# A change to a kernel

A Trainium2 kernel in Tile. Each change is traced through the code before it is run; then its result is given, and at the end why.

## The inputs

From the reference program:

~~~python
D_MODEL = 1024
BATCH = 1
SEQ = 256
DEPTH = 1
EPS = 1e-6
CONV_WIDTH = 4
MIX_WIDTH = 2 * D_MODEL
ATT_HEAD_DIM = 64
ATT_WIDTH = MIX_WIDTH // 4
ATT_HEADS = ATT_WIDTH // ATT_HEAD_DIM
Q_BLOCK = 128
SSD_HEAD_DIM = 64
SSD_WIDTH = MIX_WIDTH // 2
SSD_HEADS = SSD_WIDTH // SSD_HEAD_DIM
SSD_GROUPS = 2
SSD_STATE = 128
SSD_CHUNK = 128
SSD_CONV_DIM = SSD_WIDTH + 2 * SSD_GROUPS * SSD_STATE
DT_MIN = 0.001
DT_MAX = 0.1
LRU_WIDTH = MIX_WIDTH // 4
LRU_BLOCKS = 8
LRU_BLOCK_DIM = LRU_WIDTH // LRU_BLOCKS
LRU_C = 8.0
IN_SIZES = (ATT_WIDTH, ATT_WIDTH, ATT_WIDTH, ATT_WIDTH, ATT_HEADS,
            SSD_WIDTH, SSD_CONV_DIM, SSD_HEADS,
            LRU_WIDTH, LRU_WIDTH)
D_IN = sum(IN_SIZES)
DEPTH_2 = 2
MIX_WIDTH_2 = D_MODEL // 2
RET_HEAD_DIM = 128
RET_HEADS = MIX_WIDTH_2 // RET_HEAD_DIM
RET_CHUNK = 128
ROPE_BASE = 10000.0
RWKV_HEAD_DIM = 64
RWKV_HEADS = MIX_WIDTH_2 // RWKV_HEAD_DIM
DECAY_LORA = 64
AAA_LORA = 64
GATE_LORA = 128
CONV_WIDTH_2 = 3
N_GROUPS = 4
def setup_inputs(seed=0):
    out = dict(first_inputs(seed))
    for name, value in second_inputs(seed + 1).items():
        if name != "x":
            out[name + "_2"] = value
    return out
def setup_inputs(seed=0):
    import zlib
    import numpy as np
    out = dict(_drawn_inputs(seed))
    spreads = {}
    factors = {'q_norm_g': 7.177,
     'k_norm_g': 8.0,
     'ssd_conv_b': 2.712,
     'lru_b_a': 8.0,
     'lru_b_x': 8.0,
     'norm1_g_2': 4.027,
     'norm2_g_2': 4.43,
     'final_norm_g_2': 25.321,
     'b_ada_2': 3.425,
     'b_gate_2': 8.0,
     'ret_gn_g_2': 31.384,
     'rwkv_w_lora_2': 2.986,
     'rwkv_k_k_2': 200.0,
     'rwkv_k_a_2': 5.444,
     'rwkv_gn_g_2': 200.0,
     'b_router_group_2': 31.305,
     'b_router_expert_2': 21.041,
     'rwkv_w0_2': 3.062}
    for name, (base, spread) in spreads.items():
        noise = np.random.default_rng([zlib.crc32(name.encode()), seed]).standard_normal(out[name].shape)
        drawn = base * np.exp(spread * noise) if base else spread * noise
        out[name] = jnp.asarray(drawn.astype(out[name].dtype))
    for name, factor in factors.items():
        out[name] = (out[name] * factor).astype(out[name].dtype)
    return out
~~~

## The kernel

This version passes the check below. Parts that the changes do not touch are left out, as marked.

~~~python
import math
from contextlib import ExitStack
import numpy as np
import concourse.bass as bass
import concourse.tile as tile
from concourse import mybir
from concourse._compat import with_exitstack
F = mybir.dt.float32
I32 = mybir.dt.int32
AF = mybir.ActivationFunctionType
OP = mybir.AluOpType
AX = mybir.AxisListType
PSUM = bass.MemoryType.PSUM
D = 1024
NEG = -1.0e30
def _cols(v):
    v = np.asarray(v)
    return np.ascontiguousarray(v.reshape(-1, 128).T)
def _chunk(w):
    kp, n = w.shape
    return w.reshape(kp // 128, 128, n).transpose(1, 0, 2).reshape(128, -1)
def _rows(v):
    return np.broadcast_to(np.asarray(v).reshape(1, -1), (128, np.asarray(v).size))
class _Pack:
    def __init__(self):
        self.parts, self.at, self.n = [], {}, 0
    def add(self, name, a):
        a = np.asarray(a, np.float32) if not isinstance(a, np.ndarray) else a
        assert a.shape[0] == 128 and a.dtype == np.float32, (name, a.shape, a.dtype)
        self.at[name] = (self.n, a.shape[1])
        self.parts.append(a)
        self.n += a.shape[1]
    def done(self):
        return np.ascontiguousarray(np.concatenate(self.parts, axis=1))
def _at_rows(pairs, n=128):
    a = np.zeros((128, pairs[0][1].shape[-1] if pairs[0][1].ndim > 1 else 1), np.float32)
    for r, v in pairs:
        v = v.reshape(-1, a.shape[1])
        a[r:r + v.shape[0]] = v
    return a
def _constants():
# ... lines 42 to 55 left out
    c.add("inv", np.tile(inv, 2).reshape(128, 1))
# ... lines 57 to 83 left out
def _layout(inp):
# ... lines 85 to 91 left out
    k.add("qg", np.tile(g("q_norm_g")[0], 2).reshape(128, 1))
    k.add("kg", np.tile(g("k_norm_g")[0], 2).reshape(128, 1))
# ... lines 94 to 128 left out
    for l in range(2):
        G = lambda n: np.asarray(inp[n + "_2"])[l]
# ... lines 131 to 167 left out
FR = mybir.dt.float32r
COLS, FCOLS = 52784, 10240
AHEAD = 16
BANKS = {"mm": 4, "sm": 2, "acc": 2}
class Act:
    def __init__(self, f, hi=None, lo=None, own=()):
        self.f, self.hi, self.lo, self.own = f, hi, lo, own
class Dry:
    shape = ()
    def __getattr__(self, name):
        return self
    def __call__(self, *a, **k):
        return self
    def __getitem__(self, k):
        return self
    def __iter__(self):
        return iter(())
    def __enter__(self):
        return self
    def __exit__(self, *a):
        return False
class Plan:
    CHUNK = 4096
    def __init__(self, *rooms):
        self.rooms, self.items, self.chunks, self.windows = rooms, [], [], []
    def settle(self, end):
        self.end = end
        for it in self.items + self.chunks:
            it[2] = end if it[2] is None else it[2]
        first = {}
        for turn in range(400):
            k = self.place(first)
            if k is None:
                self.early()
                return
            first[k] = first.get(k, 0) + 1
        raise MemoryError("no plan")
    def place(self, first):
        every = self.items + self.chunks
        at, self.placed = [0] * len(every), [{}, {}]
# ... lines 208 to 230 left out
        self.at = at
# ... lines 232 to 237 left out
        for c, (n, use, drop, _) in enumerate(self.chunks):
# ... lines 239 to 257 left out
class Memory:
    def __init__(self, plan, tiles=None, fetch=None):
        self.plan, self.tiles, self.fetch = plan, tiles, fetch
        self.now, self.made, self.started, self.live, self.rings, self.got = 0, 0, 0, {}, {}, 0
        self.step()
    def step(self):
        self.now += 1
        while self.tiles is not None and self.started < len(self.plan.starts) and self.plan.starts[self.started] <= self.now:
            part, at = self.plan.at[len(self.plan.items) + self.started]
            self.fetch(self.started, self.tiles[part][:, at:at + Plan.CHUNK])
            self.started += 1
    def new(self, *sh, p=128, part=0):
        n = math.prod(sh)
        self.step()
        if self.tiles is None:
            self.plan.items.append([-(-n // 8) * 8, self.now, None, part])
            t = Dry()
        else:
            a = self.plan.at[self.made]
            t = self.tiles[part][0:p, a:a + n]
            if len(sh) > 1:
                names = "abcde"[:len(sh)]
                t = t.rearrange(f"p ({' '.join(names)}) -> p {' '.join(names)}", **{names[i]: sh[i] for i in range(1, len(sh))})
        self.live[id(t)] = (t, self.made)
        self.made += 1
        return t
    def free(self, *ts):
        self.step()
        for t in ts:
            _, k = self.live.pop(id(t))
            if self.tiles is None:
                self.plan.items[k][2] = self.now
    def chunk(self):
        self.step()
        if self.tiles is None:
            self.plan.chunks.append([Plan.CHUNK, self.now, None, 0])
        self.got += 1
        return self.got - 1
    def drop(self, k):
        self.step()
        if self.tiles is None:
            self.plan.chunks[k][2] = self.now
    def turn(self, key, *sh, bufs=2, p=128, part=0):
        if (key, sh) not in self.rings:
            self.rings[key, sh] = [[self.new(*sh, p=p, part=part) for _ in range(bufs)], -1]
        r = self.rings[key, sh]
        r[1] = (r[1] + 1) % bufs
        return r[0][r[1]]
    def done(self, *keys):
        for k in [k for k in self.rings if k[0] in keys]:
            self.free(*self.rings.pop(k)[0])
class Kernel:
    def __init__(self, ctx, tc, ap, out, cat, pat):
        self.ctx, self.tc, self.nc = ctx, tc, tc.nc
        self.ap, self.out, self.cat = ap, out, cat
        self.pat, self.lat = pat
        self.csts = {}
    def C(self, name, i=0, n=None):
        for pack, at in self.cat.items():
            if name in at and pack in self.csts:
                o, w = at[name]
                return self.csts[pack][:, o + i:o + i + (w if n is None else n)]
        raise KeyError(name)
    def P(self, name, i=0, n=1):
        o, w = self.pat[name]
        return self.pk[:, o + i:o + i + n]
    def L(self, l, name, i=0, n=1):
        o, w = self.lat[name]
        return self.lk[l][:, o + i:o + i + n]
    def load(self, src, engine=None):
        t = self.m.new(src.shape[-1])
        (engine or self.nc.gpsimd).dma_start(t, src)
        return t
# ... lines 331 to 349 left out
    def start(self, n, t):
        key = self.keys[n]
        src = self.ap[key[0]]
        for i in key[1:]:
            src = src[i]
        parts = 4 if key[0] == "wed" and key[2] == 31 else 1
        n_ = Plan.CHUNK // parts
        for i in range(parts):
            self.nc.sync.dma_start(t[:, i * n_:(i + 1) * n_], src[:, i * n_:(i + 1) * n_])
        self.chunks[n] = t
    def get(self, *key, k=8, hold=False):
        self.drop()
        while self.keys[self.m.got][0] == "ada" and key[0] != "ada":
            self.ada(*self.keys[self.m.got][1:])
            self.drop()
        n = self.m.chunk()
        assert self.keys[n] == key, (self.keys[n], key)
        v = (Dry() if self.m.tiles is None else self.chunks.pop(n)).rearrange("p (k n) -> p k n", k=k)
        if hold:
            self.held[id(v)] = (v, n)
        else:
            self.cur = n
        return v
    def drop(self, v=None):
        if v is not None:
            self.m.drop(self.held.pop(id(v))[1])
        elif self.cur is not None:
            self.m.drop(self.cur)
            self.cur = None
    def run(self, plan, dry):
        nc, tc, ctx, ap = self.nc, self.tc, self.ctx, self.ap
        pool = lambda name, **k: Dry() if dry else ctx.enter_context(tc.tile_pool(name=name, **k))
        self.small = pool("small", bufs=2)
        self.ps = pool("ps", bufs=1, space=PSUM)
        self.keys, self.chunks, self.cur, self.held, self.side = self.order(), {}, None, {}, []
        self.pool = pool
        self.m = m = Memory(plan, None if dry else [pool("memory", bufs=1).tile([128, COLS - FCOLS], F, name="memory"), None], self.start)
# ... lines 387 to 392 left out
        self.csts["cst"] = self.load(ap["cst"], nc.sync)
        self.ident = self.C("ident")
        self.pk = self.load(ap["pk"], nc.sync)
        self.csts["cst1"] = self.load(ap["cst1"], nc.sync)
        self.wfd = self.load(ap["wfd"], nc.sync)
        self.prep()
        plan.begin = m.now
        self.block1()
        for l in range(2):
            self.front(l)
            self.moe(l)
        V, o, rs, s = nc.vector, self.o, self.inv_rms(), slice(512, D)
        V.tensor_scalar(o[:, 0], o[:, 0], rs[:, 0:1], None, op0=OP.mult)
        nc.scalar.activation(o[:, 1, 0:512], o[:, 1, 0:512], AF.Copy, scale=rs[:, 1:2])
# ... lines 407 to 409 left out
    def first(self):
        return self.tc.high_priority()
    def turn_part(self, spare):
        m = self.m
        m.step()
        if m.tiles is None:
            if spare:
                m.plan.windows.append([m.now + 1, None])
            elif m.plan.windows:
                m.plan.windows[-1][1] = m.now
            return
        if m.tiles[1] is not None:
            self.part.close()
        self.part = ExitStack()
        name = "spare" if spare else "parts"
        m.tiles[1] = self.part.enter_context(self.tc.tile_pool(name=name, bufs=1)).tile([128, FCOLS], F if spare else FR, name=name)
    @property
    def mm(self):
        return self.nc.tensor.matmul
    def psb(self, tag="sm", name="pst"):
        return self.ps.tile([128, 512], F, tag=tag, bufs=BANKS[tag], name=name)
    def split(self, f, n=4):
        hi, lo = self.m.new(n, 256, part=1), self.m.new(n, 256, part=1)
        for s in (slice(i, i + 4) for i in range(0, n, 4)):
            self.nc.scalar.activation(hi[:, s], f[:, s], AF.Copy)
            self.nc.vector.tensor_tensor(lo[:, s], f[:, s], hi[:, s].bitcast(F), op=OP.subtract)
        return Act(f, hi, lo, (hi, lo))
    def unit(self, src, a, n=1024):
        hi, lo = [self.m.turn(m, 1024, bufs=2, part=1)[:, 0:n].rearrange("p (a b) -> p a b", a=a) for m in ("whi", "wlo")]
        with self.first():
            self.nc.scalar.activation(hi, src, AF.Copy)
            self.nc.vector.tensor_tensor(lo, src, hi.bitcast(F), op=OP.subtract)
        self.flush()
        return hi, lo
    def mm3(self, jobs, left):
        for out, w, a, start, _ in jobs:
            for n in range(2):
                self.mm(out, *((w[0], a[n]) if left else (a[n], w[0])), start and n == 0, False)
        for out, w, a, _, stop in jobs:
            self.mm(out, *((w[1], a[0]) if left else (a[0], w[1])), False, stop)
    def fm_pair(self, w, act, m, K=8):
        p = self.psb("mm").rearrange("p (m t) -> p m t", m=2)
        u = None
        for i in range(2):
            if K == 8:
                u, o = self.unit(w[:, :, (m + i) * 128:(m + i + 1) * 128], 8), 0
            else:
                u, o = u or self.unit(w[:, :, m * 128:(m + 2) * 128], 4), i * 128
            self.mm3([(p[:, i, :], [v[:, k, o:o + 128] for v in u], (act.hi[:, k, :], act.lo[:, k, :]), k == 0, k == K - 1) for k in range(K)], True)
        return p
    def tm(self, w, act):
        pp = [self.psb("mm") for _ in range(2)]
        ts = [slice(t * 128, (t + 1) * 128) for t in range(2)]
        for q in range(4):
            u = self.unit(w[:, 2 * q:2 * q + 2, :], 2)
            self.mm3([(pp[t], [v[:, k % 2, :] for v in u], (act.hi[:, k, ts[t]], act.lo[:, k, ts[t]]), k == 0, k == 7)
                      for t in range(2) for k in (2 * q, 2 * q + 1)], False)
        return pp
    def tm_out(self, w, act, accs, first, last):
        ts = [slice(t * 128, (t + 1) * 128) for t in range(2)]
        for k in range(4):
            u = self.unit(w[:, k:k + 1, :], 1)
            end = last and k == 3
            jobs = [(accs[t][h], [v[:, 0, h * 512:(h + 1) * 512] for v in u], (act.hi[:, k, ts[t]], act.lo[:, k, ts[t]]),
                     first and k == 0, end) for t in range(2) for h in range(2)]
            for some in (jobs[0:2], jobs[2:4]) if end else (jobs,):
                self.mm3(some, False)
    def rsqrt(self, out, in_, scale, eps, tmp):
        self.nc.vector.tensor_scalar(tmp, in_, scale, eps, op0=OP.mult, op1=OP.add)
        self.newton(out, tmp)
    def newton(self, out, v):
        V = self.nc.vector
        y = self.small.tile(list(out.shape), F, name="rsy")
        w = self.small.tile(list(out.shape), F, name="rsw")
        V.tensor_scalar(w.bitcast(I32), v.bitcast(I32), 1, None, op0=OP.logical_shift_right)
        V.tensor_scalar(y.bitcast(I32), w.bitcast(I32), -1, 0x5F3759DF, op0=OP.mult, op1=OP.add)
        V.tensor_scalar(v, v, -0.5, None, op0=OP.mult)
        for n in range(3):
            V.tensor_tensor(w, y, y, op=OP.mult)
            V.tensor_tensor(w, w, v, op=OP.mult)
            V.scalar_tensor_tensor(out if n == 2 else y, w, 1.5, y, op0=OP.add, op1=OP.mult)
    def squares(self, t, h):
        if (t, h) == (0, 0):
            self.ss = self.small.tile([128, 2, 2], F, name="ss")
        sq = self.m.turn("sq", 512)
        self.nc.scalar.activation(sq, self.x[:, t, h * 512:(h + 1) * 512], AF.Square, scale=D ** -0.5, accum_out=self.ss[:, t, h:h + 1])
    def add_x(self, accs, last=False):
        for t in range(2):
            for h in range(2):
                s = slice(h * 512, (h + 1) * 512)
                v = self.x[:, t, s]
                self.nc.vector.tensor_tensor(v, v, accs[t][h], op=OP.add)
                self.squares(t, h)
                if last and (t, h) != (1, 1):
                    self.nc.gpsimd.tensor_tensor(self.o[:, t, s], v, self.fg[:, s], op=OP.mult)
    def last_gain(self):
        self.fg = self.m.new(D)
        for h in range(2):
            p = self.psb("mm")
            for j in range(4):
                self.mm(p[:, j * 128:(j + 1) * 128], self.L(1, "fg", 4 * h + j).to_broadcast([128, 128]), self.ident, True, True)
            self.nc.scalar.activation(self.fg[:, h * 512:(h + 1) * 512], p, AF.Copy)
    def inv_rms(self):
        rs, v = [self.small.tile([128, 2], F, name=n) for n in ("rs", "ms")]
        self.nc.vector.scalar_tensor_tensor(v, self.ss[:, :, 0], 1e-6, self.ss[:, :, 1], op0=OP.add, op1=OP.add)
        self.newton(rs, v)
        self.m.done("sq")
        return rs
    def scale_x(self, xn, rs):
        self.nc.vector.tensor_scalar(xn[:, 0], self.x[:, 0], rs[:, 0:1], None, op0=OP.mult)
        self.nc.scalar.activation(xn[:, 1], self.x[:, 1], AF.Copy, scale=rs[:, 1:2])
    def flip(self, v, by8, use):
        for k in range(0, 8, 2):
            p = self.psb("mm").rearrange("p (k t) -> p k t", k=2)
            for t in range(2):
                for i in range(2):
                    self.nc.tensor.transpose(p[:, i, t * 128:(t + 1) * 128], v[:, t, k + i::8] if by8 else v[:, t, (k + i) * 128:(k + i + 1) * 128], self.ident)
            use(k, p)
    def norm_T(self, gain, shift=None):
        nc, m = self.nc, self.m
        V, A = nc.vector, nc.scalar
        xn = m.new(2, D)
        self.scale_x(xn, self.inv_rms())
        hi, lo = m.new(8, 256, part=1), m.new(8, 256, part=1)
        def on_act(out, in_, k):
            if shift is None:
                A.activation(out, in_, AF.Copy, scale=gain(k))
            else:
                A.activation(out, in_, AF.Identity, scale=gain(k), bias=shift(k))
        def on_dve(out, in_, k):
            V.tensor_scalar(out, in_, gain(k), 0.0 if shift is None else shift(k), op0=OP.mult, op1=OP.add)
        def use(k, p):
            f = m.turn("nf", 2, 256)
            for i in range(2):
                on_act(hi[:, k + i, :], p[:, i, :], k + i)
                on_dve(f[:, i], p[:, i, :], k + i)
            V.tensor_tensor(lo[:, k:k + 2], f, hi[:, k:k + 2].bitcast(F), op=OP.subtract)
        self.flip(xn, False, use)
        m.done("nf")
        m.free(xn)
        return Act(None, hi, lo, (hi, lo))
    @staticmethod
    def weave(chain, dense):
        for n in chain:
            for _ in range(1 if n is None else n):
                next(dense, None)
    def block1(self):
        nc, tc, ap, C, P = self.nc, self.tc, self.ap, self.C, self.P
        V, A, T = nc.vector, nc.scalar, nc.tensor
        mem = self.m
# ... lines 560 to 587 left out
        fac = self.small.tile([48, 1], F, name="fac")
        A.activation(fac, P("alog")[0:48], AF.Exp)
        V.tensor_scalar(val, sp, fac, -1.0, op0=OP.mult, op1=OP.mult)
        CS, RS = big(256), big(256)
# ... lines 592 to 595 left out
        ini = self.small.tile([48, 1], F, name="ini")
# ... lines 597 to 612 left out
        def conv(p, raw, out, j, wn, bn, nt):
            V.memset(raw[:, 0:3], 0.0)
            A.activation(raw[:, 3:259], p, AF.Copy)
            A.activation(out, p, AF.Identity, scale=P(wn, 3 * nt + j), bias=P(bn, j))
            for i in range(3):
                V.scalar_tensor_tensor(out, raw[:, i:i + 256], P(wn, i * nt + j), out, op0=OP.mult, op1=OP.add)
# ... lines 619 to 638 left out
        def silu(out, p):
            sg = e2("sg")
            A.activation(sg, p, AF.Sigmoid)
            V.tensor_tensor(out, sg, p, op=OP.mult)
        def turned(which, gcol, sc, qn):
            for t in range(2):
                p = self.psb().rearrange("p (j t) -> p j t", j=4)
                for j in range(4):
                    T.transpose(p[:, j, :], qn[t][:, j * 128:(j + 1) * 128], self.ident)
                V.tensor_scalar(qkv[which][:, :, t * 128:(t + 1) * 128], p, P(gcol), sc, op0=OP.mult, op1=OP.mult)
        def proj():
            last = None
            for which, gcol, sc in ((4, "qg", 0.125), (5, "kg", 1.0)):
# ... lines 652 to 654 left out
                for t in range(2):
                    qs, sq = e2("qs", bufs=4), e2("sq")
                    qn.append(qs)
                    st8 = self.small.tile([128, 8], F, name="st8")
                    tm8 = self.small.tile([128, 8], F, name="tm8")
# ... lines 660 to 680 left out
        def gates():
# ... lines 682 to 690 left out
            for g in range(2):
                w = self.get("w1", 8 + g)
                pp = self.tm(w, act)
                for t in range(2):
# ... lines 695 to 697 left out
                    s1_ = self.small.tile([128, 1], F, name="gss")
                    t1_ = self.small.tile([128, 1], F, name="gst")
# ... lines 700 to 724 left out
        def lru():
            nl = [self.small.tile([128, 4], F, name=f"nl{i}", bufs=1) for i in range(6)]
# ... lines 727 to 761 left out
        def ssd():
# ... lines 763 to 767 left out
            CB = big(4, 128)
# ... lines 769 to 800 left out
            for g in range(2):
                pys = [self.psb("acc", name="pys") for _ in range(2)]
                for e4 in range(2):
                    h0 = 8 * g + 4 * e4
                    R = e2("Rm", 4, 256)
# ... lines 806 to 825 left out
        def attention():
# ... lines 827 to 831 left out
            for t in range(2):
                n, S = t + 1, 128 * (t + 1)
                for jj in range(2):
                    lg, PT = e2("lg", 4, 256)[:, :, 0:S], e2("PT", 4, 2, 128)
                    mx = self.small.tile([128, 4], F, name="mx")
                    sm = self.small.tile([128, 4], F, name="sm")
                    for u in range(2):
                        r = slice(64 * u, 64 * u + 64)
                        p = self.psb().rearrange("p (a s) -> p a s", a=2)
                        for i in range(2):
# ... lines 842 to 851 left out
                    for h0 in range(0, 4, 4 // n):
                        p = self.psb()
                        pv = p.rearrange("p (h s q) -> p h s q", h=4 // n, s=n)
                        for i in range(4 // n):
                            for s in range(n):
                                T.transpose(pv[:, i, s, :], lg[:, h0 + i, s * 128:(s + 1) * 128], self.ident)
                        if h0:
                            V.tensor_copy(PT[:, h0:h0 + 4 // n, 0:n, :], pv)
# ... lines 860 to 873 left out
        for _ in d:
# ... lines 875 to 878 left out
        for _ in d:
# ... lines 880 to 882 left out
        accs = [[self.psb("mm", name="po") for _ in range(2)] for _ in range(2)]
# ... lines 884 to 887 left out
        V.tensor_tensor(ya, ya, z[2], op=OP.mult)
        ma = big()
        for h in range(2):
            p = self.psb().rearrange("p (j t) -> p j t", j=2)
            for i in range(2):
                for t in range(2):
                    T.transpose(p[:, i, t * 128:(t + 1) * 128], ya[:, t, (2 * h + i) * 128:(2 * h + i + 1) * 128], self.ident)
            A.activation(ma[:, 2 * h:2 * h + 2, :], p, AF.Copy)
        m = self.split(ma)
        self.tm_out(self.get("wo1", 3, k=4), m, accs, False, True)
        mem.free(ya, z[2], ma, *m.own)
        mem.done("whi", "wlo")
        mem.free(tok, self.pk, self.csts.pop("cst1"))
        self.add_x(accs)
    def prep(self):
        nc = self.nc
        self.lk, self.mod, self.rows = [], [], []
        for l in range(2):
            self.lk.append(self.load(self.ap["lk"][l], nc.sync))
            self.mod.append(self.m.new(48))
        self.sc = self.small.tile([128, 8], F, name="csil", bufs=1)
        nc.scalar.activation(self.sc, self.P("c", 0, 8), AF.Sigmoid)
        nc.vector.tensor_tensor(self.sc, self.sc, self.P("c", 0, 8), op=OP.mult)
        self.spread_c()
    def spread_c(self):
        self.cs40 = self.m.new(8, 40)
        self.nc.gpsimd.memset(self.cs40, 0.0)
        self.nc.gpsimd.tensor_copy(self.cs40[:, :, 8:9], self.sc[:, :, None])
    def rotary(self):
        nc = self.nc
        pos_f = self.m.new(256)
        pos = pos_f.bitcast(I32)
        nc.gpsimd.dma_start(pos, self.ap["pos"].to_broadcast([128, 256]))
        self.cosT = self.m.new(256)
        self.sinT = self.m.new(256)
        ang, n = self.m.new(256), self.m.new(256)
        G, A = nc.gpsimd, nc.scalar
        G.tensor_copy(ang, pos)
        G.tensor_scalar(ang, ang, self.C("inv"), None, op0=OP.mult)
        G.tensor_scalar(n, ang, 1.0 / (2.0 * math.pi), None, op0=OP.mult)
        G.tensor_scalar(n, n, 12582912.0, None, op0=OP.add)
        G.tensor_scalar(n, n, -12582912.0, None, op0=OP.add)
# ... lines 930 to 941 left out
        nc, V = self.nc, self.nc.vector
# ... lines 943 to 956 left out
    def columns(self):
# ... lines 958 to 961 left out
        for l in range(2):
            at = [n for n, r in enumerate(self.rows) if r[0] == l]
            if at:
                s = slice(4 * self.rows[at[0]][1], 4 * self.rows[at[-1]][1] + 4)
                o = self.mod[l][:, s].rearrange("p (i j) -> p i j", j=4)
                b = self.L(l, "bada", s.start, s.stop - s.start).rearrange("p (i j) -> p i j", j=4)
# ... lines 968 to 970 left out
    def flush(self, n=None):
        while self.side and n != 0:
            self.side.pop(0)()
            n = None if n is None else n - 1
    def gain_of(self, l, which):
        self.flush()
        s = self.small.tile([128, 8], F, name="gain")
        o = 24 * which
        self.nc.vector.scalar_tensor_tensor(s, self.mod[l][:, o + 8:o + 16], 1.0, self.L(l, "n1" if not which else "n2", 0, 8),
                                            op0=OP.add, op1=OP.mult)
        return (lambda k: s[:, k:k + 1]), (lambda k: self.mod[l][:, o + k:o + k + 1])
    def gate_b(self, l, which):
        self.flush()
        g = self.m.new(D)
        o = 16 if which == 0 else 40
        for h in range(2):
            p = self.psb()
            for j in range(4):
                k = o + 4 * h + j
                self.mm(p[:, j * 128:(j + 1) * 128], self.mod[l][:, k:k + 1].to_broadcast([128, 128]), self.ident, True, True)
            self.nc.scalar.activation(g[:, h * 512:(h + 1) * 512], p, AF.Copy)
        return g
    def front(self, l):
        nc, tc, ap, C, mem = self.nc, self.tc, self.ap, self.C, self.m
        V, A, T = nc.vector, nc.scalar, nc.tensor
        L = lambda n, i=0, k=1: self.L(l, n, i, k)
        big = lambda *sh: mem.new(*(sh or (4, 256)))
        e2 = lambda name, *sh, bufs=2: mem.turn(name, *(sh or (2, 256)), bufs=bufs)
        for n in ("cstf", "cstr"):
            self.csts[n] = self.load(ap[n])
        lora = self.load(ap["lora"][l])
        if l:
            self.spread_c()
        gain, shift = self.gain_of(l, 0)
        act = self.norm_T(gain, shift)
        ws = {}
        def w2(tile_):
            c = tile_ // 4
            if c not in ws:
                ws.clear()
                ws[c] = self.get("w2", l, c)
            return ws[c], tile_ % 4
        def mix(t0, out):
            w, m = w2(t0)
            p = self.fm_pair(w, act, m)
            raw, d = e2("raw", 2, 257), e2("shd")
            V.memset(raw[:, :, 0:1], 0.0)
            A.activation(raw[:, :, 1:257], p, AF.Copy)
            V.tensor_tensor(d, raw[:, :, 0:256], raw[:, :, 1:257], op=OP.subtract)
            mi = t0 if t0 < 2 else t0 - 2
            for i in range(2):
                V.scalar_tensor_tensor(out[:, i, :], d[:, i, :], L("mu", mi + i), raw[:, i, 1:257], op0=OP.mult, op1=OP.add)
# ... lines 1023 to 1035 left out
        def gate(wg, b, hf_, i, out):
            p = self.fm_pair(wg, act, i)
            for q in range(2):
                A.activation(out[:, q], p[:, q, :], AF.Sigmoid, bias=L("bg", 8 * b + 4 * hf_ + i + q))
# ... lines 1040 to 1101 left out
        for _ in d:
# ... lines 1103 to 1105 left out
        y, mg, g1, gb = ys["rwkv"], ys["merged"], ys["gate"], ys["res"]
# ... lines 1107 to 1119 left out
        accs = [[self.psb("mm", name="po") for _ in range(2)] for _ in range(2)]
# ... lines 1121 to 1130 left out
    def retention(self, l, w2, act, ys):
        nc, C, mem = self.nc, self.C, self.m
        V, A, T = nc.vector, nc.scalar, nc.tensor
# ... lines 1134 to 1152 left out
        w, _ = w2(36)
# ... lines 1154 to 1157 left out
        w, _ = w2(40)
# ... lines 1159 to 1164 left out
        po = [self.psb("acc", name="rpo") for _ in range(2)]
        for h in range(4):
            p = self.psb("mm")
# ... lines 1168 to 1180 left out
    def retained(self, l, ys, po, gr):
        nc, C, mem = self.nc, self.C, self.m
        V, A, T = nc.vector, nc.scalar, nc.tensor
# ... lines 1184 to 1187 left out
        for t in range(2):
            m4 = self.small.tile([128, 4], F, name="m4")
            v4_ = self.small.tile([128, 4], F, name="v4")
            t4 = self.small.tile([128, 4], F, name="t4")
# ... lines 1192 to 1205 left out
            p = self.psb("mm").rearrange("p (j t) -> p j t", j=2)
# ... lines 1207 to 1213 left out
    def rwkv(self, l, ys, lx, kx, rx, vx, lora):
        nc, C, mem = self.nc, self.C, self.m
        V, A, T = nc.vector, nc.scalar, nc.tensor
        L = lambda n, i=0, k=1: self.L(l, n, i, k)
# ... lines 1218 to 1245 left out
        KAP = math.exp(-0.5)
        Lc = big()
        one = C("one").to_broadcast([128, 128])
# ... lines 1249 to 1254 left out
        A.activation(kh, kh, AF.Exp, scale=-0.5)
        mid = self.small.tile([128, 4, 2, 1], F, name="mid")
        fin = self.small.tile([128, 4], F, name="fin")
# ... lines 1258 to 1260 left out
        V.tensor_tensor(L8, L8, mid8.to_broadcast([128, 8, 128]), op=OP.subtract)
        V.tensor_tensor(fin[:, :, None], Lc[:, :, 127:128], mid[:, :, 1, :], op=OP.add)
        A.activation(fin, fin, AF.Exp, scale=-KAP)
        V.tensor_tensor(sw, Lc, sw, op=OP.subtract)
        A.activation(sw, sw, AF.Exp, scale=-KAP)
        yield
        v4 = lambda t: t.rearrange("p j (c t) -> p j c t", c=2)
        V.tensor_tensor(kh, kh, kk, op=OP.mult)
        mem.free(kk)
        PR = big(4, 2, 2, 128)
        V.tensor_tensor(PR[:, :, :, 0, :], v4(sw), v4(kh), op=OP.mult)
        mem.free(sw)
        EB = big()
        A.activation(EB, Lc, AF.Exp, scale=KAP)
        A.activation(Lc, Lc, AF.Exp, scale=-KAP)
        V.tensor_tensor(kh, kh, aa, op=OP.mult)
        KB = big(4, 2, 2, 128)
# ... lines 1278 to 1281 left out
        nka = self.small.tile([128, 4], F, name="nka")
# ... lines 1283 to 1285 left out
        V.tensor_tensor(aa, aa, kx, op=OP.mult)
# ... lines 1287 to 1310 left out
        N = big(16, 128)
# ... lines 1312 to 1324 left out
        X = Xs[0]
        mem.free(N)
        S = big(4, 64)
        hs = lambda h: slice(h * 64, (h + 1) * 64)
        def scores(out, c, a, b, mask):
            for u in range(2):
                r = slice(64 * u, 64 * u + 64)
                p = self.psb().rearrange("p (j t) -> p j t", j=4)
                for j in range(4):
                    self.mm(p[:, j, :], KB[r, j, c, a, :], PR[r, j, c, b, :], True, True)
                V.tensor_tensor(out[:, u::2, :], p, C(mask)[:, None, :].to_broadcast([128, 4, 128]), op=OP.mult)
# ... lines 1336 to 1404 left out
        A.activation(rv, rv, AF.Exp, scale=-0.5)
        V.tensor_tensor(y, y, rv, op=OP.mult)
        for j in range(4):
            V.scalar_tensor_tensor(y[:, j], y[:, j], L("gn_g", j), bv[:, j], op0=OP.mult, op1=OP.add)
        V.tensor_tensor(y, y, gg, op=OP.mult)
        mem.free(sq, rv, gg, bv)
        yield
    def inverse(self, N, Xs):
        nc, mem, C = self.nc, self.m, self.C
        V, A, T = nc.vector, nc.scalar, nc.tensor
        big = lambda *sh: mem.new(*sh)
        DN = big(16, 32)
# ... lines 1417 to 1441 left out
        XD, XT = big(16, 32), big(16, 32)
        for dst, src in ((XD, Xb.rearrange("p i t -> p t i")), (XT, Xb)):
            W = mem.turn("W", 16, 2, 16)
# ... lines 1445 to 1452 left out
        X = big(16, 128)
        Xs.append(X)
        nc.gpsimd.memset(X, 0.0)
        bank = lambda: self.psb().rearrange("p (h j) -> p h j", h=16)
        p = bank()
        B1 = big(16, 32)
        for i in range(16):
            for b in range(4):
                r = slice(32 * b, 32 * b + 32)
                self.mm(p[r, i, :], DN[r, i, :], XT[r, i, :], True, True)
        A.activation(B1, p, AF.Copy)
        yield
        p, q = bank(), bank()
        for i in range(16):
            for b in range(4):
                r = slice(32 * b, 32 * b + 32)
                self.mm(p[r, i, :], B1[r, i, :], XD[r, i, :], True, True)
                self.mm(q[r, i, :], XD[r, i, :], B1[r, i, :], True, True)
        for b in range(4):
            r = slice(32 * b, 32 * b + 32)
            V.tensor_tensor(X[r, :, 32 * b:32 * b + 32], XD[r], p[r], op=OP.subtract)
        V.tensor_tensor(XT, XT, q, op=OP.subtract)
        mem.free(B1, XD, DN)
        XT2 = mem.new(16, 64, p=64)
        nc.gpsimd.memset(XT2[0:32, :, 32:64], 0.0)
        for b in range(2):
            V.tensor_copy(XT2[32 * b:32 * b + 32, :, 32 * b:32 * b + 32], XT[32 * b:32 * b + 32])
# ... lines 1480 to 1482 left out
        for i in range(16):
            for b in (0, 64):
                lo, hi = slice(b, b + 32), slice(b + 32, b + 64)
                self.mm(p[hi, i, :], N[lo, i, b + 32:b + 64], XT[lo, i, :], True, True)
        for b in (0, 64):
# ... lines 1488 to 1490 left out
        for i in range(16):
            for b in (0, 64):
                lo, hi = slice(b, b + 32), slice(b + 32, b + 64)
                self.mm(p[lo, i, :], B2[hi, i, :], X[hi, i, b + 32:b + 64], True, True)
            self.mm(q[32:64, i, :], X[32:64, i, 32:64], B2[32:64, i, :], True, True)
# ... lines 1496 to 1509 left out
            for i in range(8):
                self.mm(p[0:64, i, :], B3[64:128, 8 * g + i, :], X[64:128, 8 * g + i, 64:128], True, True)
            A.activation(X[0:64, 8 * g:8 * g + 8, 64:128], p[0:64], AF.Copy, scale=-1.0)
        mem.free(B3, XT2)
        yield
    def moe(self, l):
        nc, tc, ap, C, mem = self.nc, self.tc, self.ap, self.C, self.m
        V, A, T = nc.vector, nc.scalar, nc.tensor
        own = {}
        def sm(name, *sh):
            own[name] = mem.new(*sh)
            return own[name]
        def done(*keep):
            mem.free(*[own.pop(n) for n in list(own) if n not in keep])
        wrl = self.load(ap["wr"][l])
        wr = wrl.rearrange("p (j n) -> p j n", j=8)
        gain, shift = self.gain_of(l, 1)
        gb = self.gate_b(l, 1)
        zero = self.small.tile([128, 1], mybir.dt.bfloat16, name="zero")
        nc.gpsimd.memset(zero, 0.0)
        acc = [[self.psb(("acc", "sm")[h], name="acc") for h in range(2)] for _ in range(2)]
        for t in range(2):
            for h in range(2):
                self.mm(acc[t][h], zero.to_broadcast([128, 128]), zero.to_broadcast([128, 512]), True, False)
        p = self.psb("mm")
        for j in range(8):
            self.mm(p[:, 0:36], shift(j).to_broadcast([128, 128]), wr[:, j, :], j == 0, j == 7)
        br, wg_ = sm("br", 36), sm("wg_", 8, 36)
        V.tensor_tensor(br, p[:, 0:36], self.L(l, "br", 0, 36), op=OP.add)
        for j in range(8):
            V.tensor_scalar(wg_[:, j], wr[:, j], gain(j), None, op0=OP.mult)
        xT = mem.new(8, 256, part=1)
        self.flip(self.x, True, lambda k, p: [V.tensor_copy(xT[:, k], p[:, 0]), A.activation(xT[:, k + 1], p[:, 1], AF.Copy)])
        rs = self.inv_rms()
        p = self.psb("mm")
        for t in range(2):
            for j in range(8):
                self.mm(p[:, t * 36:t * 36 + 36], xT[:, j, t * 128:(t + 1) * 128], wg_[:, j, :], j == 0, j == 7)
# ... lines 1548 to 1553 left out
        def first_max(name, v, m, n):
            mx, eq, oh = sm(name + "m", m, 1), sm(name + "e", m, n), sm(name + "o", m, n)
            io = C("io9", 0, n)[:, None, :].to_broadcast([128, m, n])
            V.tensor_reduce(mx, v, axis=AX.X, op=OP.max)
            V.tensor_tensor(eq, v, mx.to_broadcast([128, m, n]), op=OP.is_equal)
            V.tensor_tensor(eq, eq, io, op=OP.mult)
            mi = sm(name + "i", m, 1)
            V.tensor_reduce(mi, eq, axis=AX.X, op=OP.min)
            V.tensor_tensor(oh, io, mi.to_broadcast([128, m, n]), op=OP.is_equal)
            return mx, oh
        m1, o1 = first_max("a", el, 8, 8)
        gm, og = first_max("g", gl, 2, 4)
        V.scalar_tensor_tensor(el, o1, NEG, el, op0=OP.mult, op1=OP.add)
        m2, o2 = first_max("b", el, 8, 8)
        both = sm("both", 8, 8)
        V.tensor_tensor(both, o1, o2, op=OP.add)
        og8 = og.rearrange("p t g -> p (t g)")[:, :, None].to_broadcast([128, 8, 8])
        asg, wgt = sm("asg", 2, 32), sm("wgt", 2, 32)
        by8 = lambda a: a.rearrange("p t (g e) -> p (t g) e", e=8)
        V.tensor_tensor(by8(asg), both, og8, op=OP.mult)
        one = C("one").to_broadcast([128, 128])
        p = self.psb("mm")
        self.mm(p[:, 0:64], C("strict"), asg.rearrange("p t e -> p (t e)"), True, False)
        self.mm(p[:, 32:64], one, asg[:, 0], False, True)
        count = self.psb("mm")[:, 0:32]
        self.mm(count, one, asg[:, 0], True, False)
        self.mm(count, one, asg[:, 1], False, True)
        pos = sm("pos", 2, 32)
        V.scalar_tensor_tensor(pos, p[:, 0:64].rearrange("p (t e) -> p t e", t=2), 1.0, asg, op0=OP.add, op1=OP.mult)
        ge, pg = sm("gx", 2, 4), sm("pg", 2, 1)
        V.tensor_tensor(ge, gl, gm.to_broadcast([128, 2, 4]), op=OP.subtract)
        A.activation(ge, ge, AF.Exp)
        V.tensor_reduce(pg, ge, axis=AX.X, op=OP.add)
        V.reciprocal(pg, pg)
        e2_, w1_, w2_ = [sm(n, 8, 1) for n in ("e2_", "w1_", "w2_")]
        V.tensor_tensor(e2_, m2, m1, op=OP.subtract)
        A.activation(e2_, e2_, AF.Exp)
        V.tensor_scalar(w1_, e2_, 1.0, None, op0=OP.add)
        V.reciprocal(w1_, w1_)
        V.tensor_tensor(w1_.rearrange("p (t g) o -> p t (g o)", t=2), w1_.rearrange("p (t g) o -> p t (g o)", t=2), pg.to_broadcast([128, 2, 4]), op=OP.mult)
        V.tensor_tensor(w2_, w1_, e2_, op=OP.mult)
        V.tensor_tensor(o1, o1, w1_.to_broadcast([128, 8, 8]), op=OP.mult)
        V.tensor_tensor(o2, o2, w2_.to_broadcast([128, 8, 8]), op=OP.mult)
        V.tensor_tensor(o1, o1, o2, op=OP.add)
        V.tensor_tensor(by8(wgt), o1, og8, op=OP.mult)
        done("wgt", "pos")
        mem.free(wrl)
        io = C("io32", 1, 32)[:, None, :].to_broadcast([128, 4, 32])
        S = mem.new(2, 4, 32)
        def places(g, t):
            V.tensor_tensor(S[:, t], io, pos[:, t, 4 * g:4 * g + 4, None].to_broadcast([128, 4, 32]), op=OP.is_equal)
        def group(g):
            for t in range(2):
                places(g, t)
                V.tensor_scalar(S[:, t], S[:, t], rs[:, t:t + 1], None, op0=OP.mult)
            XG = mem.turn("XG", 8, 128, bufs=1, part=1)
            for j in range(0, 8, 4):
                p = self.psb("mm").rearrange("p (j s) -> p j s", j=4)
# ... lines 1612 to 1620 left out
        def back(g):
            for t in range(2):
                places(g, t)
                V.tensor_tensor(S[:, t], S[:, t], wgt[:, t, 4 * g:4 * g + 4, None].to_broadcast([128, 4, 32]), op=OP.mult)
            SWT = mem.turn("SWT", 256, bufs=1)
            p = self.psb("mm")
            for t in range(2):
                T.transpose(p[:, t * 128:(t + 1) * 128], S[:, t].rearrange("p e s -> p (e s)"), self.ident)
            A.activation(SWT, p[:, 0:256], AF.Copy)
            return SWT
        nxt = group(0)
        over, cum, nov = sm("over", 32), sm("cum", 32), sm("nov", 1)
        V.tensor_scalar(over, count, 32.5, None, op0=OP.is_gt)
        V.tensor_tensor_scan(cum, C("one").to_broadcast([128, 32]), over, 0.0, op0=OP.mult, op1=OP.add)
        V.tensor_tensor(cum, cum, over, op=OP.mult)
        V.tensor_reduce(nov, over, axis=AX.X, op=OP.add)
        novi = sm("novi", 1).bitcast(I32)
        V.tensor_copy(novi, nov)
        wov = sm("wov", 2, 32)
        V.tensor_scalar(wov, pos, 32.5, None, op0=OP.is_gt)
        V.tensor_tensor(wov, wov, wgt, op=OP.mult)
        self.overflow(l, rs, acc, gain, shift, cum, novi, wov, gb)
        done("wgt", "pos")
        SWT = back(0)
        for e in range(32):
            g, q = divmod(e, 4)
            if q == 0:
                XG = nxt
                Y = mem.turn("Y", D, bufs=1, part=1)
            s, ps = slice(32 * q, 32 * q + 32), []
            for n in ("weg", "weu"):
                w = self.get(n, l, e)
                ps.append(self.psb("mm")[:, 0:128])
                for j in range(8):
                    for c in range(4):
                        self.mm(ps[-1][32 * c:32 * c + 32, :], XG[:, j, s], w[:, j, 128 * c:128 * c + 128], j == 0, j == 7)
            hid, h4 = mem.turn("hid", 4, 32, bufs=1), mem.turn("h4", 4, 32, bufs=1)
            hf = hid.rearrange("p j f -> p f j")
            pg, pu = [p.rearrange("p (f j) -> p f j", j=4) for p in ps]
            A.activation(hf, pg, AF.Sigmoid)
            V.tensor_tensor(hf, hf, pg, op=OP.mult)
            V.tensor_tensor(hf, hf, pu, op=OP.mult)
            V.transpose(h4.rearrange("p j s -> p (j s)"), hid.rearrange("p j f -> p (j f)"))
            if q == 3 and g < 7:
                nxt = group(g + 1)
            if (l, e) == (1, 30):
                self.last_gain()
            wd = self.get("wed", l, e, k=4)
            p = self.psb("mm")
            for j in range(4):
                for c in range(4):
                    self.mm(p[32 * c:32 * c + 32, 0:256], h4[:, j, :], wd[:, j, 256 * c:256 * c + 256], j == 0, j == 3)
            r = slice(32 * q, 32 * q + 32)
            for c in range(4):
                s = slice(256 * c, 256 * c + 256)
                V.tensor_tensor(Y[r, s], p[32 * c:32 * c + 32, 0:256], gb[32 * c:32 * c + 32, s], op=OP.mult)
            if q == 3:
                for t in range(2):
                    for h in range(2):
                        self.mm(acc[t][h], SWT[:, t * 128:(t + 1) * 128], Y[:, h * 512:(h + 1) * 512], False, e == 31)
                if g < 7:
                    SWT = back(g + 1)
        done()
        mem.free(gb, S)
        mem.done("SWT", "XG", "Y", "hid", "h4")
        if l == 0:
            self.turn_part(False)
        else:
            self.o = mem.new(2, D)
        self.add_x(acc, l == 1)
    def load_value(self, t, **k):
        return 0 if self.m.tiles is None else self.nc.values_load(t, **k)
    def overflow(self, l, rs, acc, gain, shift, cum, novi, wov, gb):
        nc, tc, ap, C, mem = self.nc, self.tc, self.ap, self.C, self.m
        V, A, T = nc.vector, nc.scalar, nc.tensor
        n = self.load_value(novi[0:1, 0:1], min_val=0, max_val=16)
        it = mem.new(1)
        V.memset(it, 0.0)
        sel, wc, ei, ef = [mem.new(k) for k in (32, 2, 1, 1)]
        eii = ei.bitcast(I32)
        tmp = mem.new(2, 32)
        with tc.If(n > 0):
            with tc.For_i(0, n, 1):
                V.tensor_scalar(it, it, 1.0, None, op0=OP.add)
                V.tensor_scalar(sel, cum, it, None, op0=OP.is_equal)
                V.tensor_tensor(tmp, wov, sel[:, None, :].to_broadcast([128, 2, 32]), op=OP.mult)
                V.tensor_reduce(wc, tmp, axis=AX.X, op=OP.add)
                V.tensor_tensor(tmp[:, 0], C("io32", 0, 32), sel, op=OP.mult)
                V.tensor_reduce(ef, tmp[:, 0], axis=AX.X, op=OP.add)
                V.tensor_copy(eii, ef)
                e = self.load_value(eii[0:1, 0:1], engines=[mybir.EngineType.SP], min_val=0, max_val=31)
                for t in range(2):
                    diag, wt = mem.new(128), mem.new(512, part=1)
                    V.tensor_scalar(diag, self.ident, rs[:, t:t + 1], None, op0=OP.mult)
                    pp = [self.psb("mm", name="ovp") for _ in range(2)]
                    for k in range(0, 8, 4):
                        p = self.psb("mm").rearrange("p (k t) -> p k t", k=4)
# ... lines 1718 to 1731 left out
                    p = self.psb("mm")
                    for j in range(4):
                        T.transpose(p[:, j * 128:(j + 1) * 128], hh[:, j::4], self.ident)
                    A.activation(hq.rearrange("p j t -> p (j t)"), p, AF.Copy)
                    mem.free(hh)
                    wt = mem.new(512, part=1)
                    pp = [self.psb("mm", name="ovp") for _ in range(2)]
# ... lines 1739 to 1744 left out
                    for h in range(2):
                        V.scalar_tensor_tensor(xt, pp[h], wc[:, t:t + 1], gb[:, h * 512:(h + 1) * 512], op0=OP.mult, op1=OP.mult)
                        self.mm(acc[t][h], self.ident, xt, False, False)
                    mem.free(xt)
        mem.free(it, sel, wc, ei, ef, tmp)
@with_exitstack
def tile_kernel(ctx: ExitStack, tc: tile.TileContext, ap, out, cat, pat):
    plan = Plan(COLS - FCOLS, FCOLS)
    k = Kernel(ctx, Dry(), ap, out, cat, pat)
    k.run(plan, True)
    plan.settle(k.m.now + 1)
    k = Kernel(ctx, tc, ap, out, cat, pat)
    k.run(plan, False)
    k.part.close()
def kernel(**inputs):
# ... lines 1760 to 1764 left out
    for name, a in arrays.items():
        feed[f"in_{name}_dram"] = a
        ap[name] = nc.dram_tensor(f"in_{name}_dram", a.shape, mybir.dt.from_np(a.dtype), kind="ExternalInput").ap()
    out = nc.dram_tensor("out_0_dram", (1, 256, D), F, kind="ExternalOutput").ap()
# ... lines 1769 to 1773 left out
~~~

## The check

Each version is built for the chip and then run in the instruction-level simulator with its race detector on. The run must end, and the outputs must be finite and agree with the reference within bounds. A version can fail by a data race, a semaphore race, a deadlock, NaN or inf, wrong values, a read of memory that it has not written, or a refusal by the build. The simulator fills memory that was never written with NaN and refuses most reads of bytes that still belong to an earlier tile. Tile gives a tile its slot at its first write; tiles of one tag take their slots in the order in which the code first writes them, while other ready work may be reordered; a deadlock over slots is found when the kernel is built.

## Change 1, to the kernel above

~~~diff
--- before.py
+++ after.py
@@ -426,6 +426,14 @@
     @property
     def mm(self):
         return self.nc.tensor.matmul
+    def fill(self, n):
+        now, zero, p = self.tc.cur_priority, self.zero, self.psb("mm")
+        if self.m.tiles is None:
+            return
+        self.tc.cur_priority = now + 2000
+        for _ in range(n):
+            self.mm(p, zero.to_broadcast([128, 128]), zero.to_broadcast([128, 512]), True, True)
+        self.tc.cur_priority = now
     def psb(self, tag="sm", name="pst"):
         return self.ps.tile([128, 512], F, tag=tag, bufs=BANKS[tag], name=name)
     def split(self, f, n=4):
@@ -908,6 +916,8 @@
         self.sc = self.small.tile([128, 8], F, name="csil", bufs=1)
         nc.scalar.activation(self.sc, self.P("c", 0, 8), AF.Sigmoid)
         nc.vector.tensor_tensor(self.sc, self.sc, self.P("c", 0, 8), op=OP.mult)
+        self.zero = self.small.tile([128, 1], mybir.dt.bfloat16, name="zero", bufs=1)
+        nc.gpsimd.memset(self.zero, 0.0)
         self.spread_c()
     def spread_c(self):
         self.cs40 = self.m.new(8, 40)
@@ -1001,6 +1011,7 @@
         lora = self.load(ap["lora"][l])
         if l:
             self.spread_c()
+        self.fill(32)
         gain, shift = self.gain_of(l, 0)
         act = self.norm_T(gain, shift)
         ws = {}
@@ -1525,8 +1536,7 @@
         wr = wrl.rearrange("p (j n) -> p j n", j=8)
         gain, shift = self.gain_of(l, 1)
         gb = self.gate_b(l, 1)
-        zero = self.small.tile([128, 1], mybir.dt.bfloat16, name="zero")
-        nc.gpsimd.memset(zero, 0.0)
+        zero = self.zero
         acc = [[self.psb(("acc", "sm")[h], name="acc") for h in range(2)] for _ in range(2)]
         for t in range(2):
             for h in range(2):
@@ -1647,6 +1657,8 @@
             if q == 0:
                 XG = nxt
                 Y = mem.turn("Y", D, bufs=1, part=1)
+                if g == 7:
+                    nc.gpsimd.memset(Y[96:128], 0.0)
             s, ps = slice(32 * q, 32 * q + 32), []
             for n in ("weg", "weu"):
                 w = self.get(n, l, e)
@@ -1671,17 +1683,36 @@
                 for c in range(4):
                     self.mm(p[32 * c:32 * c + 32, 0:256], h4[:, j, :], wd[:, j, 256 * c:256 * c + 256], j == 0, j == 3)
             r = slice(32 * q, 32 * q + 32)
+            if e == 31:
+                V.tensor_tensor(Y1, p[:, 0:256], gb1, op=OP.mult)
+                for t in range(2):
+                    for c in range(4):
+                        a = slice(32 * c, 32 * c + 32)
+                        self.mm(acc[t][c // 2][:, c % 2 * 256:c % 2 * 256 + 256], SWT1[a, t * 128:(t + 1) * 128], Y1[a], False, c % 2 == 1)
+                break
             for c in range(4):
                 s = slice(256 * c, 256 * c + 256)
                 V.tensor_tensor(Y[r, s], p[32 * c:32 * c + 32, 0:256], gb[32 * c:32 * c + 32, s], op=OP.mult)
-            if q == 3:
+            if q == 3 or e == 30:
                 for t in range(2):
                     for h in range(2):
-                        self.mm(acc[t][h], SWT[:, t * 128:(t + 1) * 128], Y[:, h * 512:(h + 1) * 512], False, e == 31)
-                if g < 7:
+                        self.mm(acc[t][h], SWT[:, t * 128:(t + 1) * 128], Y[:, h * 512:(h + 1) * 512], False, False)
+                if q == 3:
                     SWT = back(g + 1)
+                if e == 27:
+                    SWT1, Y1, gb1 = [mem.new(256) for _ in range(3)]
+                    for c in range(4):
+                        a = slice(32 * c, 32 * c + 32)
+                        nc.gpsimd.tensor_copy(gb1[a], gb[a, 256 * c:256 * c + 256])
+                    for t in range(2):
+                        V.tensor_tensor(S[:, t], io, pos[:, t, 31:32, None].to_broadcast([128, 4, 32]), op=OP.is_equal)
+                        V.tensor_tensor(S[:, t], S[:, t], wgt[:, t, 31:32, None].to_broadcast([128, 4, 32]), op=OP.mult)
+                    p = self.psb("mm")
+                    for t in range(2):
+                        T.transpose(p[:, t * 128:(t + 1) * 128], S[:, t].rearrange("p e s -> p (e s)"), self.ident)
+                    A.activation(SWT1, p[:, 0:256], AF.Copy)
         done()
-        mem.free(gb, S)
+        mem.free(gb, S, SWT1, Y1, gb1)
         mem.done("SWT", "XG", "Y", "hid", "h4")
         if l == 0:
             self.turn_part(False)
~~~

### Trace

1. Hunks in order.
- `fill`: new method, one "mm" PSUM tile, n zero matmuls at priority +2000.
- `prep`: `self.zero`, bf16 [128,1], tag "zero", bufs=1, GpSimd memset.
- `front`: `self.fill(32)` before `gain_of`.
- `moe` head: `zero = self.zero` replaces the local tile and its memset.
- Loop head: `memset(Y[96:128], 0.0)` on GpSimd at g=7, q=0; `Y` lives in part 1.
- Loop tail: e=31 gets a path through `Y1`, `gb1`, `SWT1` into `acc`; the group matmul also fires at e=30 and never carries stop; e=27 builds `SWT1`, `gb1`.
- Free list gains the three buffers.

2. `self.zero`. `prep` writes it before `block1`; `fill` and both `moe` calls read it later. It is the only tile of its tag now, so no other tile takes its slot. The removed memset carried only the GpSimd-to-PE dependency, which the tile tracking now draws from `prep`.

3. `fill`, dry pass. `self.tc` is `Dry`, and `psb` returns `Dry`; the return comes before `now + 2000`. No `m.step()` or `m.new` is called, so the dry and real passes count the same steps.

4. `fill`, real pass. Output [128,512] fp32 is 2 KiB, one bank. Operands match the form in `moe`: bf16 broadcasts in SBUF, both starting at partition 0. Each matmul has start and stop set and overwrites its own bank with zeros; nothing reads it. Does the late priority lock the four "mm" slots? The tile is first written in code order, before the four `flip` tiles of `norm_T`. The fill matmuls need only `zero` and one slot. Earlier "mm" tiles (`accs` in `block1`, the loop tiles in `moe`) are released by VectorE reads that do not depend on `fill`. The fourth `flip` tile waits for a slot, which either the fill or the first `flip` tile frees. No cycle forms.

5. Control flow of the tail. `q == 3` occurs at e=3,...,27,31. At 31 the `break` comes first, so `back(g + 1)` runs for g=0..6 as before. At e=30 (q=2) the group matmul fires, `back` does not. `SWT1, Y1, gb1` are made at e=27 in both passes, in part 0 (fp32), 256 columns each, 3 KiB a partition. `Plan.place` is partly left out; the total cannot be formed.

6. The e=30 matmul reads all 128 rows of `Y` with `SWT` from `back(7)`. Rows 0:32, 32:64, 64:96 are written at e=28, 29, 30. Rows 96:128 come from the memset at e=28. `turn("Y", bufs=1)` returns the same buffer, and the e=27 matmul reads it earlier; both accesses are on one tile, so Tile orders the memset after that read. Zero rows times finite `SWT[96:128]` add nothing, and expert 31 is left for later. The memset starts at partition 96 over 32 partitions, a quadrant start. The dtype of part 1 follows `turn_part`: `F if spare else FR`. Here `Y` feeds a matmul beside the fp32 `SWT`, and `moe` ends with `self.turn_part(False)`, which points to the fp32 spare pool during the loop; the call that selects it is not printed.

7. `gb1`. `tensor_copy(gb1[a], gb[a, 256c:256c+256])` for c=0..3 covers partitions 0:32 through 96:128, SBUF to SBUF, the same partitions on both sides. Each copy reads `gb`, written by ScalarE in `gate_b`, not a previous GpSimd output. All of `gb1` is written before e=31.

8. `SWT1`. `S` is overwritten after the transposes of `back(7)` read it, a tracked dependency. `S[:, t]` becomes four copies of expert 31's one-hot times `wgt`, so after the transpose partition 32c+s holds slot s for every c. Two transposes fill `p[:, 0:256]`, exactly what ScalarE copies. After e=27 `group` is not called again (`g < 7` fails at e=31), so `S` has no later user.

9. `Y1`. At e=31 `p[32c:32c+32, 0:256]` holds output columns 256c..256c+256 for 32 slots. `Y1 = p[:, 0:256] * gb1` has one PSUM input and one SBUF input, legal on VectorE. Quadrant c of `Y1` matches quadrant c of `gb1` and of `SWT1`.

10. Final matmuls, by hand for t=0:
- c=0: operands at partitions 0:32, output `acc[0][0][:, 0:256]`.
- c=1: partitions 32:64, output `acc[0][0][:, 256:512]`.
- c=2: partitions 64:96, output `acc[0][1][:, 0:256]`.
- c=3: partitions 96:128, output `acc[0][1][:, 256:512]`.
t=1 repeats this on `acc[1][0]`, `acc[1][1]`. Column 512·(c//2)+256·(c%2) equals 256c, so the arithmetic is right. Written-bits: the zero matmul with start set covered the whole bank on 128 partitions, and no later start touches it, so each adds. Stop falls on the last matmul per bank; the Trainium skill, "PSUM — Partial Sum Buffer", states that the last flag has no observable effect.

11. Neighbours on TensorE. The Trainium skill, "TensorE: Matmul & The Clock Gate", states that the row tile follows the operands' start partition and that matmuls in distinct row groups run concurrently, a few ns apart. With K=32, c=0 is row tile 0 and c=1 is row tile 32. Both have M=128, so both write all four quadrants of the single bank of `acc[0][0]`. Does anything separate them? They are adjacent in the loop, both ready once `Y1` is written. Their columns are disjoint, so no data dependency exists, and two TensorE writes to one bank get queue order only from Tile. The Trainium skill, "PSUM — Partial Sum Buffer", states that different row tiles may not access one bank at once, that software must synchronise them, and that such writes of one tiling mode into one bank and quadrant raise the collision error. The pair c=0/c=1 conflicts, and so do c=2/c=3 and both pairs of t=1.

12. Do the existing 32-row matmuls contradict this? In `inverse`, `self.mm(p[r, i, :], DN[r, i, :], XT[r, i, :], ...)` moves the output quadrant with the row tile, so neighbours land in different quadrants. In `scores`, each `u` takes its own `self.psb()`, one bank per row tile. The expert matmuls use K=128 with column tiles. The new loop has neither separation.

13. Remainder. `mem.free(gb, S, SWT1, Y1, gb1)` frees live ids; `add_x` reads every `acc` bank after the last PE write.

14. Weighing. Shapes, values, first writes and slots close in steps 2 to 10. A refusal over space or over the dtype of `Y` in the memset would come earlier but rests on unprinted lines. The fault the printed lines show is the unordered pair of row-tile matmuls into `acc[0][0]` at e=31 of layer 0, present wherever the two are issued adjacent as written. The forecast is a PSUM bank conflict reported as a data race.

Verdict before the run: it fails with a data race (chance of passing: 14 in 100).

### Result

The version failed with a data race.

~~~text
PsumBankConflict: PSUM bank conflict (core 0): PE WRITE(acc_5529) and the earlier PE WRITE(acc_5529) both use PSUM bank 6, partitions 0-31, and nothing orders them: the earlier instruction is PE instruction #6679 and engine PE is only synchronized with PE instructions through #6672. PSUM collision: two Tensor Engine matmuls from different row tiles (stationary operands at SBUF partitions 0 and 32, tiling mode 32x128) write the same PSUM bank quadrant (partitions 0-127 and 0-127) without ordering. The PE array runs different row tiles of one tiling mode concurrently; on trn2 this is NRT error 1004 (PSUM_COLLISION) at 4 or more fp32 columns per matmul and silently wrong sums at 1-2 columns.
Prior Instruction I-9232 :  PE Matmult wait:S[DVE_49]>=1246 out=[dt.float32@acc_5529_set:[[512, 128], [1, 256]]] in=[dt.float32@memory_64_set+5528:[[42544, 32], [1, 256]], dt.float32@memory_64_set+5272:[[42544, 32], [1, 128]]] start_tensor_calc=False stop_tensor_calc=False tile_size=(32, 128) tile_position=(0, 0) 
Current Instruction I-9233 :  PE Matmult out=[dt.float32@acc_5529_set+256:[[512, 128], [1, 256]]] in=[dt.float32@memory_64_set+1366936:[[42544, 32], [1, 256]], dt.float32@memory_64_set+1366680:[[42544, 32], [1, 128]]] start_tensor_calc=False stop_tensor_calc=True tile_size=(32, 128) tile_position=(32, 0)  update:S[PE_49]+=5
~~~

## Trying a fix

Step 11 found it: I-9232 and I-9233 are its c=0 and c=1, at partitions 0 and 32, writing bank 6 through acc_5529, unordered after #6672. Each bank needs one row tile; two 512-column halves give that for all four pairs without waits.

~~~diff
--- before.py
+++ after.py
@@ -1680,14 +1680,16 @@
             wd = self.get("wed", l, e, k=4)
             p = self.psb("mm")
+            parts = 2 if e == 31 else 4
+            wide = D // parts
             for j in range(4):
-                for c in range(4):
-                    self.mm(p[32 * c:32 * c + 32, 0:256], h4[:, j, :], wd[:, j, 256 * c:256 * c + 256], j == 0, j == 3)
+                for c in range(parts):
+                    self.mm(p[32 * c:32 * c + 32, 0:wide], h4[:, j, :], wd[:, j, wide * c:wide * c + wide], j == 0, j == 3)
             r = slice(32 * q, 32 * q + 32)
             if e == 31:
-                V.tensor_tensor(Y1, p[:, 0:256], gb1, op=OP.mult)
+                V.tensor_tensor(Y1[0:64], p[0:64], Y1[0:64], op=OP.mult)
                 for t in range(2):
-                    for c in range(4):
-                        a = slice(32 * c, 32 * c + 32)
-                        self.mm(acc[t][c // 2][:, c % 2 * 256:c % 2 * 256 + 256], SWT1[a, t * 128:(t + 1) * 128], Y1[a], False, c % 2 == 1)
+                    for h in range(2):
+                        a = slice(32 * h, 32 * h + 32)
+                        self.mm(acc[t][h], SWT1[a, t * 128:(t + 1) * 128], Y1[a], False, True)
                 break
             for c in range(4):
@@ -1701,8 +1703,8 @@
                     SWT = back(g + 1)
                 if e == 27:
-                    SWT1, Y1, gb1 = [mem.new(256) for _ in range(3)]
-                    for c in range(4):
-                        a = slice(32 * c, 32 * c + 32)
-                        nc.gpsimd.tensor_copy(gb1[a], gb[a, 256 * c:256 * c + 256])
+                    SWT1, Y1 = mem.new(256), mem.new(512)
+                    for h in range(2):
+                        a = slice(32 * h, 32 * h + 32)
+                        nc.gpsimd.tensor_copy(Y1[a], gb[a, 512 * h:512 * h + 512])
                     for t in range(2):
                         V.tensor_tensor(S[:, t], io, pos[:, t, 31:32, None].to_broadcast([128, 4, 32]), op=OP.is_equal)
@@ -1713,5 +1715,5 @@
                     A.activation(SWT1, p[:, 0:256], AF.Copy)
         done()
-        mem.free(gb, S, SWT1, Y1, gb1)
+        mem.free(gb, S, SWT1, Y1)
         mem.done("SWT", "XG", "Y", "hid", "h4")
         if l == 0:
~~~

At e=31 row tile 0 now writes only acc[t][0] and row tile 32 only acc[t][1]: four matmuls, four banks, no shared pair. Y1 holds the gain and then the product in place, so 256 + 512 columns replace three times 256; the total of 768 stays, though one block of 512 may be placed differently. Down-projection outputs fill one bank exactly. A second fault hidden behind the first remains possible, but passing is likely. Chance of passing: 82 in 100.

The patched version passed the check.

The pass confirms that the matmuls at `e == 31` no longer collide and that the 512-column `Y1` fits the plan; the patched version was not run on a chip. It cures the fault: at `e == 31` each `acc` bank is written from one row tile only. The early `e == 30` sum and the single final product remain; the down-projection of expert 31 uses two column tiles instead of four. "Each bank needs one row tile" is too strong: `inverse` shares a bank across different output quadrants.

## Why change 1 failed

The deciding rule is the one that step 11 states: two TensorE writes from different row tiles of one tiling mode may not meet in one bank and quadrant unless software orders them, disjoint columns included. The matmuls write 256 columns, so by the message a chip would report NRT error 1004 (PSUM_COLLISION). Before the change, `self.mm(acc[t][h], SWT[:, ...], Y[:, ...], False, e == 31)` used 128-partition operands, a single row tile, for expert 31 as well.

The trace in hindsight. The forecast was right. Step 11 decided it. Step 4 is false in "released by VectorE reads": the "mm" tile in `back` is read only by ScalarE, in `A.activation(SWT, p[:, 0:256], AF.Copy)`. Step 6 is false in "`moe` ends with `self.turn_part(False)`": that call runs only under `if l == 0`. Steps 5 and 6 rested on left-out lines, namely `place` and the call that selects part 1. The build succeeded, which settles space, the slots of `fill` and acceptance of the memset. The c=2/c=3 and t=1 pairs were not reported, since the run stopped at the first; the patched version holds none of them. It keeps the memset of `Y[96:128]`, the group matmul at e=30 and the building of `SWT1`, so its pass bears out the values of step 6 and, for the partitions 0 to 63 of `SWT1` that it still reads, those of step 8. The 256-column layout of steps 7, 9 and 10 was replaced and its values were never compared.

To carry over. When a change splits a matmul into operand slices that start at different row tiles and write one PSUM bank, list row tile, bank and output quadrant for the matmuls that no wait separates. Different row tiles of one tiling mode in one bank and quadrant can collide even on disjoint columns unless a wait or an explicit drain orders them.
